# Layer 0 expert weight prefetch on the sync queue: new order and new waits for the loads of the first three experts

A Trainium2 kernel in raw Bass, reviewed for correctness before it was run.

## The reference

~~~python
import math
import jax, jax.numpy as jnp
from jax import lax
import numpy as np
D_MODEL = 1024
BATCH = 1
SEQ = 1024
DEPTH = 2
CHUNK = 64
N_MIXERS = 2
N_SB_LAYERS = (DEPTH + 1) // 2
N_CV_LAYERS = DEPTH // 2
SB_HEADS = 16
SB_HEAD_DIM = D_MODEL // SB_HEADS
Q_BLOCK = 128
CONV_WIDTH = 31
N_EXPERTS = 16
N_GROUPS = 4
EXPERTS_PER_GROUP = N_EXPERTS // N_GROUPS
TOP_K = 2
D_EXPERT = 512
EXPERT_BLOCK = 256
NORM_EPS = 1e-6
kernel_name = "hybrid_stickbreak_conformer_groupmoe"
def rms_norm(x, g):
    xf = x.astype(jnp.float32)
    y = xf * lax.rsqrt(jnp.mean(xf * xf, axis=-1, keepdims=True) + NORM_EPS)
    return (y * g.astype(jnp.float32)).astype(x.dtype)
def layer_norm(x, g, b):
    xf = x.astype(jnp.float32)
    mu = jnp.mean(xf, axis=-1, keepdims=True)
    var = jnp.mean(jnp.square(xf - mu), axis=-1, keepdims=True)
    y = (xf - mu) * lax.rsqrt(var + NORM_EPS) * g.astype(jnp.float32) + b.astype(jnp.float32)
    return y.astype(x.dtype)
def modulate(h, shift, scale):
    return h * (1 + scale[:, None, :]) + shift[:, None, :]
def stick_breaking_attention(q, k, v):
    S = q.shape[2]
    inv_sqrt_d = 1.0 / math.sqrt(q.shape[-1])
    outs = []
    for qb in range(S // Q_BLOCK):
        q0, q1 = qb * Q_BLOCK, (qb + 1) * Q_BLOCK
        qi = q[:, :, q0:q1]
        kj = k[:, :, :q1]
        vj = v[:, :, :q1]
        z = jnp.einsum('bhqd,bhkd->bhqk', qi, kj).astype(jnp.float32) * inv_sqrt_d
        t_idx = q0 + jnp.arange(Q_BLOCK)[:, None]
        s_idx = jnp.arange(q1)[None, :]
        mask = s_idx < t_idx
        log_beta = jax.nn.log_sigmoid(z)
        log_1m_beta = jnp.where(mask, jax.nn.log_sigmoid(-z), 0.0)
        acc = lax.cumsum(log_1m_beta, axis=3, reverse=True) - log_1m_beta
        a = jnp.where(mask, jnp.exp(log_beta + acc), 0.0)
        outs.append(jnp.einsum('bhqk,bhkd->bhqd', a.astype(v.dtype), vj))
    return jnp.concatenate(outs, axis=2)
def stick_breaking_mixer(h, w_qkv, w_o):
    B, S, D = h.shape
    qkv = (h @ w_qkv).reshape(B, S, 3, SB_HEADS, SB_HEAD_DIM)
    q = qkv[:, :, 0].transpose(0, 2, 1, 3)
    k = qkv[:, :, 1].transpose(0, 2, 1, 3)
    v = qkv[:, :, 2].transpose(0, 2, 1, 3)
    o = stick_breaking_attention(q, k, v).transpose(0, 2, 1, 3).reshape(B, S, D)
    return o @ w_o
def conformer_conv_module(h, w_in, b_in, w_dw, b_dw, ln_g, ln_b, w_out, b_out):
    D = h.shape[-1]
    u = h @ w_in + b_in
    u = u[..., :D] * jax.nn.sigmoid(u[..., D:])
    u = lax.conv_general_dilated(
        u, w_dw[:, None, :].astype(u.dtype),
        window_strides=(1,), padding=[(CONV_WIDTH - 1, 0)],
        dimension_numbers=('NWC', 'WIO', 'NWC'), feature_group_count=D) + b_dw
    u = jax.nn.silu(layer_norm(u, ln_g, ln_b))
    return u @ w_out + b_out
def route(hf, w_router, b_router):
    T = hf.shape[0]
    scores = jax.nn.sigmoid((hf @ w_router).astype(jnp.float32))
    sel = scores + b_router.astype(jnp.float32)
    sel_g = sel.reshape(T, N_GROUPS, EXPERTS_PER_GROUP)
    group_score = jnp.sum(lax.top_k(sel_g, TOP_K)[0], axis=-1)
    g = jnp.argmax(group_score, axis=-1)
    in_group = jnp.take_along_axis(sel_g, g[:, None, None], axis=1)[:, 0]
    _, local = lax.top_k(in_group, TOP_K)
    idx = g[:, None] * EXPERTS_PER_GROUP + local
    w = jnp.take_along_axis(scores, idx, axis=1)
    w = w / jnp.sum(w, axis=-1, keepdims=True)
    return idx.astype(jnp.int32), w
def moe_ffn(h, w_router, b_router, w_gate, w_up, w_down):
    B, S, D = h.shape
    T = B * S
    TK = T * TOP_K
    hf = h.reshape(T, D)
    idx, wts = route(hf, w_router, b_router)
    flat_e = idx.reshape(-1)
    flat_tok = jnp.repeat(jnp.arange(T, dtype=jnp.int32), TOP_K)
    flat_w = wts.reshape(-1)
    counts = jax.ops.segment_sum(jnp.ones((TK,), jnp.int32), flat_e, num_segments=N_EXPERTS)
    padded = (counts + EXPERT_BLOCK - 1) // EXPERT_BLOCK * EXPERT_BLOCK
    pad_end = jnp.cumsum(padded)
    pad_start = pad_end - padded
    start = jnp.cumsum(counts) - counts
    order = jnp.argsort(flat_e)
    se = flat_e[order]
    dest = pad_start[se] + (jnp.arange(TK, dtype=jnp.int32) - start[se])
    n_rows = TK + N_EXPERTS * EXPERT_BLOCK
    n_blk = n_rows // EXPERT_BLOCK
    row_tok = jnp.full((n_rows,), T, jnp.int32).at[dest].set(flat_tok[order])
    row_w = jnp.zeros((n_rows,), jnp.float32).at[dest].set(flat_w[order])
    blk_e = jnp.minimum(jnp.searchsorted(pad_end, jnp.arange(n_blk) * EXPERT_BLOCK, side='right'),
                        N_EXPERTS - 1).astype(jnp.int32)
    h_pad = jnp.concatenate([hf, jnp.zeros((1, D), hf.dtype)], axis=0)
    xb = h_pad[row_tok].reshape(n_blk, EXPERT_BLOCK, D)
    def expert_block(args):
        xe, e = args
        return (jax.nn.silu(xe @ w_gate[e]) * (xe @ w_up[e])) @ w_down[e]
    yb = lax.map(expert_block, (xb, blk_e)).reshape(n_rows, D)
    y = jnp.zeros((T + 1, D), yb.dtype).at[row_tok].add(yb * row_w[:, None].astype(yb.dtype))
    return y[:T].reshape(B, S, D)
def setup_inputs(seed: int = 0) -> dict:
    key = jax.random.key(seed)
    ks = jax.random.split(key, 24)
    D, F, E = D_MODEL, D_EXPERT, N_EXPERTS
    nrm = lambda k, shape, s: jax.random.normal(k, shape, jnp.float32) * s
    return {
        "x": nrm(ks[0], (BATCH, SEQ, D), 1.0),
        "c": nrm(ks[1], (BATCH, D), 1.0),
        "norm1_g": 1.0 + nrm(ks[2], (DEPTH, D), 0.02),
        "norm2_g": 1.0 + nrm(ks[3], (DEPTH, D), 0.02),
        "w_ada": nrm(ks[4], (DEPTH, D, 6 * D), 0.5 * D ** -0.5),
        "b_ada": nrm(ks[5], (DEPTH, 6 * D), 0.02),
        "sb_w_qkv": nrm(ks[6], (N_SB_LAYERS, D, 3 * D), D ** -0.5),
        "sb_w_o": nrm(ks[7], (N_SB_LAYERS, D, D), D ** -0.5),
        "cv_w_in": nrm(ks[8], (N_CV_LAYERS, D, 2 * D), D ** -0.5),
        "cv_b_in": nrm(ks[9], (N_CV_LAYERS, 2 * D), 0.02),
        "cv_w_dw": nrm(ks[10], (N_CV_LAYERS, CONV_WIDTH, D), CONV_WIDTH ** -0.5),
        "cv_b_dw": nrm(ks[11], (N_CV_LAYERS, D), 0.02),
        "cv_ln_g": 1.0 + nrm(ks[12], (N_CV_LAYERS, D), 0.02),
        "cv_ln_b": nrm(ks[13], (N_CV_LAYERS, D), 0.02),
        "cv_w_out": nrm(ks[14], (N_CV_LAYERS, D, D), D ** -0.5),
        "cv_b_out": nrm(ks[15], (N_CV_LAYERS, D), 0.02),
        "w_router": nrm(ks[16], (D, E), D ** -0.5),
        "b_router": nrm(ks[17], (E,), 0.01),
        "moe_w_gate": nrm(ks[18], (DEPTH, E, D, F), D ** -0.5),
        "moe_w_up": nrm(ks[19], (DEPTH, E, D, F), D ** -0.5),
        "moe_w_down": nrm(ks[20], (DEPTH, E, F, D), F ** -0.5),
        "final_g": 1.0 + nrm(ks[21], (D,), 0.02),
    }
def reference(x, c, norm1_g, norm2_g, w_ada, b_ada, sb_w_qkv, sb_w_o,
              cv_w_in, cv_b_in, cv_w_dw, cv_b_dw, cv_ln_g, cv_ln_b, cv_w_out, cv_b_out,
              w_router, b_router, moe_w_gate, moe_w_up, moe_w_down, final_g):
    cond = jax.nn.silu(c)
    for layer in range(DEPTH):
        mod = cond @ w_ada[layer] + b_ada[layer]
        sh1, sc1, g1, sh2, sc2, g2 = jnp.split(mod, 6, axis=-1)
        h = modulate(rms_norm(x, norm1_g[layer]), sh1, sc1)
        j = layer // N_MIXERS
        if layer % N_MIXERS == 0:
            y = stick_breaking_mixer(h, sb_w_qkv[j], sb_w_o[j])
        else:
            y = conformer_conv_module(h, cv_w_in[j], cv_b_in[j], cv_w_dw[j], cv_b_dw[j],
                                      cv_ln_g[j], cv_ln_b[j], cv_w_out[j], cv_b_out[j])
        x = x + g1[:, None, :] * y
        h = modulate(rms_norm(x, norm2_g[layer]), sh2, sc2)
        x = x + g2[:, None, :] * moe_ffn(h, w_router, b_router,
                                        moe_w_gate[layer], moe_w_up[layer], moe_w_down[layer])
    return rms_norm(x, final_g)
_drawn_inputs = setup_inputs
def setup_inputs(seed=0):
    import zlib
    import numpy as np
    out = dict(_drawn_inputs(seed))
    spreads = {}
    factors = {'cv_b_in': 4.233,
     'cv_b_dw': 3.283,
     'cv_ln_g': 3.633,
     'cv_ln_b': 4.353,
     'cv_b_out': 3.555,
     'final_g': 2.75}
    for name, (base, spread) in spreads.items():
        noise = np.random.default_rng([zlib.crc32(name.encode()), seed]).standard_normal(out[name].shape)
        drawn = base * np.exp(spread * noise) if base else spread * noise
        out[name] = __import__('jax').numpy.asarray(drawn.astype(out[name].dtype))
    for name, factor in factors.items():
        out[name] = (out[name] * factor).astype(out[name].dtype)
    return out
~~~

## The kernel before

This version passed the check below.

Parts that the change does not touch are left out, as marked.

~~~python
from contextlib import ExitStack
import concourse.bass as bass
from concourse import mybir
P = 128
T, D, F, E = 1024, 1024, 512, 16
HEADS, HD = 16, 64
TT, DC = T // P, D // P
GROUPS, EPG = 4, 4
CW = 31
EPS = 1e-6
PIECE = DC * 512
ADA = 12
FIRST_ADA = 4
REST_ADA = 2 * ADA - FIRST_ADA
ADA_GROUPS = REST_ADA // 4
GROUP_AFTER = (4, 7, 9, 12, 14)
UNIT = 32
QUARTERS = P // UNIT
MINBLK = 2
MAXBLK = 2 * T // UNIT + MINBLK * (E - 2)
TABLE = MAXBLK + 4
PARTS = 4
QUARTER = D // QUARTERS
FIRST = 5
TILES = (FIRST, TT - FIRST)
WIDTH = (P * FIRST, T - P * FIRST)
TAPS = 4
TAP_SETS = 8
SUMMED = [(0, 3), (1, 0), (1, 1), (1, 2), (1, 3)]
VECTOR = [(0, c) for c in (0, 1, 2, 4, 5, 6, 7)] + [(1, c) for c in range(4, DC)]
TURNED = [(0, 0), (0, 1), (0, 2), (0, 4), (0, 3), (0, 5), (0, 6), (0, 7),
          (1, 4), (1, 0), (1, 5), (1, 1), (1, 2), (1, 6), (1, 3), (1, 7)]
GATED_AT = {(0, 19): 1, (1, 6): 2, (1, 25): 3, (2, 12): 4, (2, 30): 5, (3, 27): 6, (4, 15): 7, (4, 26): 8, (5, 6): 9,
            (5, 17): 10, (6, 3): 11, (6, 19): 12, (7, 8): 13, (7, 16): 14, (7, 22): 15}
MEASURED_AT, SCALED_AT = (7, 15), (7, 18)
TURNED_AFTER = {2: 0, 4: 1, 6: 2, 7: 3, 8: 4, 10: 5, 12: 6, 14: 7}
SUMMED_AFTER = {5: 0, 10: 1, 11: 2, 12: 3}
def trunk(nc, x, c_col, b_ada, final_g, vec_cols, b_out, b_router, w_router, w_ada, w_qkv, w_o, w_in, w_out,
          w_gate_up, w_down, w_taps, out):
    f32, i32 = mybir.dt.float32, mybir.dt.int32
    ALU, ACT, AX = mybir.AluOpType, mybir.ActivationFunctionType, mybir.AxisListType
    ds = bass.ds
    mod_dram = nc.dram_tensor("mod_rows", (2 * 6 * D,), f32, kind="Internal").ap()
    h_dram = [nc.dram_tensor(f"h_rows{l}", (T, D), f32, kind="Internal").ap() for l in range(2)]
    y_dram = [nc.dram_tensor(f"expert_rows{l}", (MAXBLK * UNIT, D), f32, kind="Internal").ap() for l in range(2)]
    ctx = ExitStack()
    with ctx:
        def sb(name, shape, dt=f32):
            return ctx.enter_context(nc.sbuf_tensor(name, shape, dt))
        def sem(name):
            return ctx.enter_context(nc.semaphore(name))
# ... lines 52 to 99 left out
        UW = T + CW - 1
# ... lines 101 to 115 left out
        scT = oT[:, 0:2, :]
        hflat = hT[:, :, :].rearrange("p c t -> p (c t)")
        xg = [hflat[:, QUARTER * u:QUARTER * (u + 1)] for u in range(2)]
        xs = hflat[:, 768:768 + QUARTER]
        xs_c = xs.rearrange("p (c t) -> p c t", c=DC)
        xT = hflat[:, 512:768].rearrange("p (c t) -> p c t", c=DC)
        sg, ha, haT = hflat[:, 1024:1152], hflat[:, 1152:1280], hflat[:, 1280:1408]
        yo = [hflat[:, 1792 + QUARTER * u:1792 + QUARTER * (u + 1)] for u in range(2)]
        spare = kv[:, 3 * PIECE:4 * PIECE]
        wset = [[ring[:, 0, :], ring[:, 1, :]], [kv[:, 0:PIECE], kv[:, PIECE:2 * PIECE]],
                [hflat[:, DC * P * 4:DC * P * 8], spare]]
        wdown = [[ring[:, 2, D * f:D * (f + 1)] for f in range(QUARTERS)],
                 [kv[:, 2 * PIECE + D * f:2 * PIECE + D * (f + 1)] for f in range(QUARTERS)],
                 [bcA[:, :], bcB[:, :], oT[:, :, :].rearrange("p c t -> p (c t)"), pbuf[:, 0, 0:D]]]
        ygat = [kv[:, 2 * D * b:2 * D * (b + 1)].rearrange("p (k d) -> p k d", k=2) for b in range(4)]
        hots = hflat[:, 2304:2304 + TT * (3 * UNIT + TABLE)].bitcast(mybir.dt.bfloat16)
        low_hot, low_row, low_tile = (
            hots[:, 2 * TT * UNIT * k:2 * TT * UNIT * (k + 1)].rearrange("p (n s) -> p n s", s=UNIT) for k in range(3))
        high_hot = hots[:, 6 * TT * UNIT:6 * TT * UNIT + 2 * TT * TABLE].rearrange("p (n b) -> p n b", b=TABLE)
        def tmp(n, w=E):
            return spare[:, n * P:n * P + TT * w].rearrange("p (t e) -> p t e", t=TT)
        route_both, route_run, reset = (
            spare[:, n * P:n * P + E * (TT + 1)].rearrange("p (e t) -> p e t", t=TT + 1) for n in (24, 26, 28))
        ps = ctx.enter_context(nc.psum_tensor("ps", [P, 8 * 512], f32))
        def bank(b, n=1):
            return ps[:, 512 * b:512 * (b + n)]
        const_made, quarters_made = sem("const_made"), sem("quarters_made")
        x_loaded, cols_loaded = [sem(f"x_loaded{h}") for h in range(2)], sem("cols_loaded")
        cond_made = sem("cond_made")
        zeros_made = sem("zeros_made")
        ada_loaded = [sem(f"ada_loaded{u}") for u in range(2)]
        last_loaded = [sem(f"last_loaded{b}") for b in range(2)]
        first_cols_loaded, chunk_made = sem("first_cols_loaded"), sem("chunk_made")
        bias_loaded = [sem(f"bias_loaded{u}") for u in range(2)]
        row_stored = [sem(f"row_stored{u}") for u in range(2)]
        ada_used, ada_row, row_turned = sem("ada_used"), sem("ada_row"), sem("row_turned")
        bias_zeroed, ada_step, ada_summed, ada_reduced, row_kept = (
            sem("bias_zeroed"), sem("ada_step"), sem("ada_summed"), sem("ada_reduced"), sem("row_kept"))
        bc_loaded, gate_loaded, modc_loaded, modc_made = (sem("bc_loaded"), sem("gate_loaded"), sem("modc_loaded"),
                                                          sem("modc_made"))
        root_done = sem("root_done")
        sq_done, h_made, h_turned, h_kept, h_kept2 = (sem("sq_done"), sem("h_made"), sem("h_turned"), sem("h_kept"),
                                                      sem("h_kept2"))
        h_stored = [sem(f"h_stored{b}") for b in range(4)]
        at_loaded = [sem(f"at_loaded{k}") for k in range(3)]
        proj_done, proj_kept = sem("proj_done"), sem("proj_kept")
        z_done, sig_done, omega_done, scanned = sem("z_done"), sem("sig_done"), sem("omega_done"), sem("scanned")
        prob_made, prob_turned, probT_kept, av_done = (sem("prob_made"), sem("prob_turned"), sem("probT_kept"),
                                                       sem("av_done"))
        oT_kept, wo_done, wo_scaled, x_again, x_made = (sem("oT_kept"), sem("wo_done"), sem("wo_scaled"),
                                                        sem("x_again"), sem("x_made"))
        cv_loaded = [sem(f"cv_loaded{k}") for k in range(3)]
        values_done, gates_done, usig_done, u_done, conv_done = (
            sem("values_done"), sem("gates_done"), sem("usig_done"), sem("u_done"), sem("conv_done"))
        conv_turned, conv_kept, diag_made, taps_summed, taps_kept = (
            sem("conv_turned"), sem("conv_kept"), sem("diag_made"), sem("taps_summed"), sem("taps_kept"))
        ln_root, ln_scaled, bn_made, normed, turned_back, ln_done = (
            sem("ln_root"), sem("ln_scaled"), sem("bn_made"), sem("normed"), sem("turned_back"),
            sem("ln_done"))
        x_biased, shift_loaded = sem("x_biased"), [sem(f"shift_loaded{u}") for u in range(2)]
        out_done, out_kept, out_read, out_used = sem("out_done"), sem("out_kept"), sem("out_read"), sem("out_used")
        both = lambda name: [sem(f"{name}{l}") for l in range(2)]
        scT_made = both("scT_made")
        logits_done, score_done, picked, counted, hot_made = (
            both("logits_done"), both("score_done"), both("picked"), both("counted"), both("hot_made"))
        bounds_made, table_summed, table_made = both("bounds_made"), both("table_summed"), both("table_made")
        w_loaded = [[sem(f"w_loaded{s}{k}") for k in range(3)] for s in range(3)]
        warmed, idx_made, idx_next = sem("warmed"), both("idx_made"), both("idx_next")
        x_gathered = [[sem(f"x_gathered{l}{u}") for u in range(2)] for l in range(2)]
        x_turned, x_scaled, xT_kept = both("x_turned"), both("x_scaled"), both("xT_kept")
        up_done, silu_done, ha_made, haT_kept = both("up_done"), both("silu_done"), both("ha_made"), both("haT_kept")
        down_done, y_kept = both("down_done"), both("y_kept")
        stored = both("stored")
        y_gathered = [sem(f"y_gathered{b}") for b in range(4)]
        x_added, rows_stored = both("x_added"), both("rows_stored")
        y_stored = [[sem(f"y_stored{l}{u}") for u in range(2)] for l in range(2)]
        dve_step, g_loaded = sem("dve_step"), sem("g_loaded")
        final_made, out_stored = sem("final_made"), [sem(f"out_stored{b}") for b in range(2)]
        block = ctx.enter_context(nc.Block())
        MOD = [(0, 0, 1, 2), (0, 3, 4, 5), (1, 0, 1, 2), (1, 3, 4, 5), (0, 3, 4, 5), (1, 3, 4, 5)]
        def set_of(e):
            return e % 3 if e < E - 1 else 1
        def pieces_before(l, e):
            return l * sum(set_of(o) == set_of(e) for o in range(E)) + sum(set_of(o) == set_of(e) for o in range(e))
        def qk_bank(n):
            return 0 if n % 2 else 6
        PAIRS = TT * DC
        def turn_chunks(qb):
            return 1 if qb < TT // 2 else 2
        def chunks_before(g):
            return sum(turn_chunks(h // HEADS) for h in range(g))
        def z_of(p, u):
            qb = p // DC
            return bank(2 * u + p % 2) if qb < TT // 2 else bank(2 * u, 2)
        def wo_bank(qb, half):
            return bank(7) if qb < TT - 1 else bank(2 + half)
        def turn_bank(n, t):
            if n == 1:
                return 4 * (t % 2)
            return (2, 4, 2, 4, 2, 0, 2, 0)[t] if n == 3 else (0, 2, 0, 2, 4, 2, 4, 2)[t] if n == 0 else 0 if t == TT - 1 else 2 * (t % 2)
        def logits_bank(l, half):
            return 4 + half if l else 7 - half
        def turned_there(n, t):
            return max([k for k in range(t) if turn_bank(n, k) == turn_bank(n, t)], default=-1)
        def gates_bank(i):
            return (4, 6, 2)[2 * i % 3]
        def values_bank(i):
            return (4, 6, 2)[(2 * i + 1) % 3]
        def parts(h, b):
            return ps[:, 512 * b:512 * (b + 2 - h)].rearrange("p (b t) -> p b t", t=512)[
                :, :, 0:WIDTH[h] // (2 - h)]
        def in_parts(h, ap):
            return ap.rearrange("p (b t) -> p b t", b=2 - h)
        def back_bank(g):
            return (4, 6)[g % 2] if g < FIRST else 0
        def out_bank(t, half):
            return bank((2 if t < FIRST else 6) + half)
        def shifted(n, q):
            w = WIDTH[SUMMED[n][0]] + TAPS * (TAP_SETS - 1)
            if n == 0:
                return pflat[:, w * q:w * (q + 1)] if q < 3 else bcA[:, 0:w]
            if n % 2:
                return pflat[:, w * q:w * (q + 1)]
            return (bcA, bcB)[q // 2][:, w * (q % 2):w * (q % 2 + 1)]
        tap_set = oT[:, :, :].rearrange("p c t -> p (c t)")
        def sums_bank(n):
            return (0, 3, 7, 5, 3)[n]
        def reduced_after(cc):
            return sum(cc >= after for after in GROUP_AFTER)
        def mod_row(l, j):
            return mod_dram[(6 * l + j) * D:(6 * l + j + 1) * D].partition_broadcast(P)
        def mod_quarter(l, j, q):
            at = (6 * l + j) * D + QUARTER * q
            return mod_dram[at:at + QUARTER].rearrange("(c r) -> r c", r=UNIT)
        def mod_col(l, j):
            return mod_dram[(6 * l + j) * D:(6 * l + j + 1) * D].rearrange("(c p) -> p c", p=P)
        def xtile(t):
            return xq[:, t, :, :].rearrange("p c j -> p (c j)")
        @block.sync
        def _(sp):
            sp.dma_start(cols[:, :], vec_cols).then_inc(cols_loaded, 16)
            sp.dma_start(wr[:, :, :], w_router).then_inc(cols_loaded, 16)
            sp.dma_start(brt[:, :], b_router.partition_broadcast(P)).then_inc(cols_loaded, 16)
            def load_x(h):
                tiles = slice(TT // 2 * h, TT // 2 * (h + 1))
                sp.dma_start(xq[:, tiles, :, :].rearrange("p t c j -> p t (c j)"),
                             x[P * TT // 2 * h:P * TT // 2 * (h + 1), :].rearrange("(t p) d -> p t d", p=P)
                             ).then_inc(x_loaded[h], 16)
            load_x(0)
            for n in range(FIRST_ADA - 1):
                sp.dma_start(ada_first[n], w_ada[n]).then_inc(at_loaded[(n + 2) % 3], 16)
            for b in range(2):
                cs = slice(PIECE // 2 * b, PIECE // 2 * (b + 1))
                sp.dma_start(ada_first[3][:, cs], w_ada[3][:, cs]).then_inc(last_loaded[b], 16)
            for j in range(8):
                if j < 3:
                    sp.wait_ge(ada_used, (2, 3, 4)[j])
                else:
                    sp.wait_ge(proj_done, (4, 8, 12, 16, 32)[j - 3])
                if j == 0:
                    sp.dma_start(ring[:, 0, 0:D], w_qkv[0][:, 0:D]).then_inc(first_cols_loaded, 16)
                    load_x(1)
                    sp.dma_start(ring[:, 0, D:PIECE], w_qkv[0][:, D:PIECE]).then_inc(at_loaded[0], 16)
                else:
                    sp.dma_start(ring[:, j % 3, :], w_qkv[j] if j < 6 else w_o[j - 6]).then_inc(at_loaded[j % 3], 16)
                if j == 2:
                    for u in range(2):
                        sp.dma_start(vslot[u], w_ada[FIRST_ADA + u]).then_inc(ada_loaded[u], 16)
                if 2 <= j <= 4:
                    with sp.Fori(*((1, 4), (4, 7), (7, REST_ADA // 2))[j - 2]) as i:
                        for u in range(2):
                            sp.wait_ge(ada_summed, 2 * i + u - 1)
                            sp.dma_start(vslot[u], w_ada[ds(2 * i + u + FIRST_ADA, 1)].rearrange("a p n -> (a p) n")
                                         ).then_inc(ada_loaded[u], 16)
            for l in range(2):
                sp.wait_ge(stored[l], 16)
            def part(ap, q):
                return ap[:, PIECE // PARTS * q:PIECE // PARTS * (q + 1)]
            def load_gate_up(s, k, src):
                for q in range(PARTS):
                    sp.dma_start(part(wset[s][k], q), part(src, q)).then_inc(w_loaded[s][k], 16)
            def load_down(s, src):
                for f in range(QUARTERS):
                    sp.dma_start(wdown[s][f], src[:, D * f:D * (f + 1)]).then_inc(w_loaded[s][2], 16)
            def first_expert(l, e, k):
                if k == 2:
                    load_down(e, w_down[l * E + e])
                else:
                    load_gate_up(e, k, w_gate_up[2 * (l * E + e) + k])
            def experts(l):
                sp.wait_ge(score_done[l], 1)
                first_expert(l, 2, 0)
                for b in range(4):
                    sp.wait_ge(h_stored[b], 16 * TT // 4 * (l + 1))
                first_expert(l, 2, 2)
                sp.wait_ge(x_turned[l], 1)
                first_expert(l, 2, 1)
                with sp.Fori(1, E // 3) as i:
                    for s in range(3):
                        ends = sp.value_load(bounds[0:1, ds(3 * i + s - 2, 1)], min_val=1, max_val=MAXBLK)
                        sp.wait_ge(up_done[l], ends)
                        for k in range(2):
                            load_gate_up(s, k, w_gate_up[ds(6 * i + 2 * s + 2 * l * E + k, 1)].rearrange("a p n -> (a p) n"))
                        sp.wait_ge(down_done[l], ends)
                        load_down(s, w_down[ds(3 * i + s + l * E, 1)].rearrange("a p n -> (a p) n"))
                ends = sp.value_load(bounds[0:1, E - 2:E - 1], min_val=1, max_val=MAXBLK)
                sp.wait_ge(up_done[l], ends)
                for k in range(2):
                    load_gate_up(1, k, w_gate_up[2 * (l * E + E - 1) + k])
                sp.wait_ge(down_done[l], ends)
                load_down(1, w_down[l * E + E - 1])
            sp.wait_ge(av_done, PAIRS)
            sp.wait_ge(sq_done, 2 * TT - 1)
            first_expert(0, 0, 2)
            sp.wait_ge(wo_done, 2 * TT)
            for k in range(2):
                first_expert(0, 0, k)
            sp.wait_ge(h_turned, 2 * TT)
            for b in range(4):
                sp.wait_ge(h_stored[b], 16 * TT // 4)
            for k in range(3):
                first_expert(0, 1, k)
            experts(0)
            sp.dma_start(w_tap, w_taps).then_inc(cols_loaded, 16)
            def load_shifted(n):
                h, c = SUMMED[n]
                sp.wait_ge(u_done, DC * h + c + 1)
                if n:
                    sp.wait_ge(taps_summed, max(1, n - 1))
                if n == 2:
                    sp.wait_ge(conv_turned, TURNED.index(SUMMED[0]) + 1)
                for j in range(TAPS):
                    w = WIDTH[h] + TAPS * (TAP_SETS - 1) - j // 3
                    for q in range(QUARTERS):
                        sp.dma_start(shifted(n, q)[32 * j:32 * j + 32, 0:w],
                                     u_all[32 * q:32 * q + 32, c, WIDTH[0] * h + j:WIDTH[0] * h + j + w]
                                     ).then_inc(shift_loaded[n and 1 - n % 2], 16)
            for j in range(10):
                if j == 5:
                    load_shifted(0)
                if j == 7:
                    for n in (1, 2, 3):
                        load_shifted(n)
                if j == 8:
                    load_shifted(4)
                if j >= 3:
                    sp.wait_ge(gates_done if j % 2 else values_done, 2 * (j - 1) if j % 2 else 2 * (j - 2))
                src = w_in[j % 4] if j < 8 else w_out[j - 8]
                for q in range(PARTS):
                    sp.dma_start(part(ring[:, j % 3, :], q), part(src, q)).then_inc(cv_loaded[j % 3], 16)
            sp.wait_ge(turned_back, 2 * TT)
            sp.wait_ge(x_biased, 1)
            first_expert(1, 0, 1)
            for k in range(2):
                first_expert(1, 1, k)
            sp.wait_ge(out_done, 2 * TT)
            for k in (0, 2):
                first_expert(1, 0, k)
            sp.wait_ge(out_used, FIRST)
            first_expert(1, 1, 2)
            experts(1)
            ends = sp.value_load(bounds[0:1, E:E + 1], min_val=1, max_val=MAXBLK)
            sp.wait_ge(down_done[1], ends)
            sp.dma_start(bcA[:, :], final_g.partition_broadcast(P)).then_inc(g_loaded, 16)
            for t in range(TT):
                sp.wait_ge(final_made, t + 1)
                sp.dma_start(out[t * P:(t + 1) * P, :], pbuf[:, t % 2, 0:D]).then_inc(out_stored[t % 2], 16)
            for b in range(2):
                sp.wait_ge(out_stored[b], 16 * TT // 2)
        @block.gpsimd
        def _(pool):
            nc.gpsimd.memset(ident[:, :], 0.0)
            nc.gpsimd.memset(upper[:, :], 1.0)
            nc.gpsimd.memset(ones[:, :], 1.0)
            nc.gpsimd.memset(maskb[:, :], 0.0)
            nc.gpsimd.memset(eps[:, :], EPS)
            nc.gpsimd.memset(quarter_of[:, :], 3.0)
            nc.gpsimd.memset(identb[:, :], 0.0)
            nc.gpsimd.memset(cond_wide, 0.0)
            nc.gpsimd.memset(pbuf[:, :, D:D + 2], 1.0).then_inc(const_made, 1)
            pool.wait_ge(const_made, 1)
            nc.gpsimd.affine_select(out=ident[:, :], in_=ident[:, :], compare_op=ALU.not_equal, fill=1.0, base=0,
                                    pattern=[[-1, P]], channel_multiplier=1)
            nc.gpsimd.affine_select(out=maskb[:, :], in_=maskb[:, :], compare_op=ALU.is_gt, fill=-1e30, base=0,
                                    pattern=[[-1, P]], channel_multiplier=1)
            for q in (3, 2, 1):
                nc.gpsimd.affine_select(out=quarter_of[:, :], in_=quarter_of[:, :], compare_op=ALU.is_ge,
                                        fill=float(q - 1), base=-UNIT * q, pattern=[[0, 1]], channel_multiplier=1
                                        ).then_inc(quarters_made, 1)
                pool.wait_ge(quarters_made, 4 - q)
            nc.gpsimd.affine_select(out=identb[:, :], in_=identb[:, :], compare_op=ALU.not_equal, fill=1.0, base=0,
                                    pattern=[[-1, P]], channel_multiplier=1)
            nc.gpsimd.affine_select(out=upper[:, :], in_=upper[:, :], compare_op=ALU.is_gt, fill=0.0, base=0,
                                    pattern=[[1, P]], channel_multiplier=-1).then_inc(const_made, 1)
            for n, (pattern, base, mul, width) in enumerate((([[P, TT]], 0, 1, TT), ([[0, TT], [-1, GROUPS]], GROUPS, 0,
                                                              TT * GROUPS), ([[0, TT], [-1, E]], E, 0, TT * E))):
                if n:
                    pool.wait_ge(dve_step, n)
                nc.gpsimd.iota(iota_i[:, 0:width], pattern=pattern, base=base, channel_multiplier=mul).then_inc(
                    const_made, 1)
            def load_modc(n):
                l, shift, scale, gate = MOD[n]
                with nc.allow_non_contiguous_dma("a vector by its chunks, to columns"):
                    for k, j in enumerate((shift, scale)):
                        if n >= 4:
                            for q in range(QUARTERS):
                                pool.dma_start(modc[UNIT * q:UNIT * (q + 1), n, k, :],
                                               mod_quarter(l, j, q)).then_inc(modc_loaded, 16)
                        else:
                            pool.dma_start(modc[:, n, k, :], mod_col(l, j)).then_inc(modc_loaded, 16)
            def load_gate(l, j):
                pool.dma_start(bcC[:, :], mod_row(l, j)).then_inc(gate_loaded, 16)
            def load_gate_quarters(l, j):
                for q in range(QUARTERS):
                    at = (6 * l + j) * D + QUARTER * q
                    pool.dma_start(bcC[UNIT * q:UNIT * (q + 1), 0:QUARTER],
                                   mod_dram[at:at + QUARTER].partition_broadcast(UNIT)).then_inc(gate_loaded, 16)
            def store_h(n, t):
                pool.wait_ge(h_made, TT * n + t + 1)
                pool.dma_start(h_dram[n // 2][t * P:(t + 1) * P, :], hrow(n, t)).then_inc(h_stored[t % 4], 16)
            pool.wait_ge(bias_zeroed, 1)
            def store_rows(g):
                pool.wait_ge(row_kept, g + 1)
                for k in range(4):
                    m = FIRST_ADA + 4 * g + k
                    pool.dma_start(mod_dram[512 * m:512 * (m + 1)].unsqueeze(0), ada_out[32 * k:32 * k + 1, g % 2, :]
                                   ).then_inc(row_stored[g % 2], 16)
            for n in range(REST_ADA):
                if n >= 2:
                    pool.wait_ge(ada_summed, n - 1)
                pool.dma_start(bias[0:1, n % 2, :], b_ada[:, 512 * (FIRST_ADA + n):512 * (FIRST_ADA + n + 1)]
                               ).then_inc(bias_loaded[n % 2], 16)
                if n >= 5 and n % 4 == 1:
                    store_rows(n // 4 - 1)
            store_rows(ADA_GROUPS - 1)
            for u in range(2):
                pool.wait_ge(row_stored[u], 64 * ((ADA_GROUPS + 1 - u) // 2))
            for n in range(1, 6):
                load_modc(n)
            load_gate(0, 2)
            for qb in range(TT):
                if qb:
                    pool.wait_ge(x_made, 2 * qb)
                pool.dma_start(bcB[:, :], x[qb * P:(qb + 1) * P, :]).then_inc(x_again, 16)
                if qb in (3, 4):
                    if qb == 3:
                        pool.wait_ge(zeros_made, 1)
                    pool.dma_start(y_dram[qb - 3][MINBLK * E * UNIT:, :].rearrange("(b p) d -> p b d", p=P),
                                   ring[:, 2, 0:D].unsqueeze(1).to_broadcast([P, (MAXBLK - MINBLK * E) * UNIT // P, D])).then_inc(
                                       stored[qb - 3], 16)
            def moe(l):
                for b in range(4):
                    pool.wait_ge(h_stored[b], 16 * TT // 4 * (l + 1))
                nc.gpsimd.memset(idx_now[:, :], 0).then_inc(idx_made[l], 1)
                pool.wait_ge(score_done[l], 1)
                pool.wait_ge(idx_made[l], 1)
                pool.indirect_dma_start(
                    out=xg[0], out_offset=None, in_=h_dram[l].rearrange("t (q d) -> (t q) d", q=QUARTERS),
                    in_offset=bass.IndirectOffsetOnAxis(ap=idx_now[:, 0:1], axis=0)).then_inc(warmed, 16)
                pool.wait_ge(warmed, 16 * l + 16)
                pool.wait_ge(table_made[l], 1)
                def gather(u):
                    pool.indirect_dma_start(
                        out=xg[u], out_offset=None, in_=h_dram[l].rearrange("t (q d) -> (t q) d", q=QUARTERS),
                        in_offset=bass.IndirectOffsetOnAxis(ap=idx_now[:, u:u + 1], axis=0)).then_inc(x_gathered[l][u], 16)
                for u in range(2):
                    nc.gpsimd.tensor_copy(idx_now[:, u:u + 1], slot_tok[:, u:u + 1]).then_inc(idx_made[l], 1)
                    pool.wait_ge(idx_made[l], u + 2)
                    gather(u)
                pairs = pool.value_load(bounds[0:1, E + 1:E + 2], min_val=1, max_val=MAXBLK // 2)
                with pool.Fori(0, pairs) as i:
                    for u in range(2):
                        pool.wait_ge(x_turned[l], 2 * i + u + 1)
                        nc.gpsimd.tensor_copy(idx_now[:, u:u + 1],
                                              slot_tok[:, ds(2 * i + u + 2, 1)]).then_inc(idx_next[l], 1)
                        pool.wait_ge(table_made[l], 1)
                        pool.wait_ge(idx_next[l], 2 * i + u + 1)
                        gather(u)
                pool.wait_ge(rows_stored[l], 1)
                for t in range(TT):
                    if t >= 4:
                        pool.wait_ge(x_added[l], t - 3)
                    for k in range(2):
                        pool.indirect_dma_start(
                            out=ygat[t % 4][:, k, :], out_offset=None, in_=y_dram[l],
                            in_offset=bass.IndirectOffsetOnAxis(ap=dest[:, k, t:t + 1], axis=0)
                        ).then_inc(y_gathered[t % 4], 16)
            for t in range(TT - 1):
                store_h(1, t)
            nc.gpsimd.iota(iota_i[:, :], pattern=[[1, P]], base=0, channel_multiplier=0).then_inc(const_made, 1)
            pool.wait_ge(x_made, 2 * TT)
            store_h(1, TT - 1)
            load_gate_quarters(0, 5)
            moe(0)
            load_gate(1, 2)
            def make_taps(n):
                c = SUMMED[n][1]
                shape = [P, QUARTERS * TAP_SETS, 32]
                nc.gpsimd.tensor_tensor(tap_set.rearrange("p (s m) -> p s m", m=32),
                                        fold.unsqueeze(1).to_broadcast(shape),
                                        w_tap[:, 32 * c:32 * c + 32].unsqueeze(2).to_broadcast(shape),
                                        ALU.mult).then_inc(diag_made, 1)
            pool.wait_ge(cols_loaded, 64)
            pool.wait_ge(diag_made, 1)
            pool.wait_ge(h_made, 3 * TT)
            make_taps(0)
            for n in range(1, len(SUMMED)):
                pool.wait_ge(taps_summed, n)
                make_taps(n)
            pool.wait_ge(values_done, 2 * DC)
            pool.dma_start(b_gated, b_out.partition_broadcast(P)).then_inc(bc_loaded, 16)
            for t in range(TT):
# ... lines 528 to 532 left out
        def _(act):
# ... lines 534 to 548 left out
            def norm_keep(n, t):
                act.wait_ge(h_turned, TT * n + t + 1)
                for c in range(4):
                    ins = nc.scalar.activation(hT[:, c, t * P:(t + 1) * P],
# ... lines 553 to 564 left out
            for h in range(2):
# ... lines 566 to 569 left out
                for t in range(TT // 2 * h, TT // 2 * (h + 1)):
# ... lines 571 to 573 left out
                    else:
                        act.wait_ge(h_turned, t + 1)
                        nc.scalar.activation(hT[:, 0:4, t * P:(t + 1) * P],
                                             bank(turn_bank(0, t)).rearrange("p (c j) -> p c j", c=4), ACT.Copy
# ... lines 578 to 731 left out
            def keep_out(n):
                act.wait_ge(out_done, n + 1)
                nc.scalar.activation(xt[0][:, n // 2, 512 * (n % 2):512 * (n % 2) + 512], out_bank(n // 2, n % 2),
                                     ACT.Copy).then_inc(out_kept, 1)
            act.wait_ge(h_turned, 3 * TT)
            for i in range(1, 2 * DC):
                gate(i)
# ... lines 739 to 817 left out
        def _(dve):
# ... lines 819 to 823 left out
            V = nc.vector
# ... lines 825 to 829 left out
            def norm_scale(n, t):
# ... lines 831 to 838 left out
                if t >= 4 and n != 1:
                    dve.wait_ge(h_turned, TT * n + t - 3)
                    if n == 3:
                        dve.wait_ge(h_stored[t % 4], 16 * (TT // 4 + t // 4))
                V.tensor_scalar(hrow(n, t), xtile(t), rstd[:, t:t + 1], None, ALU.mult).then_inc(h_made, 1)
            def norm_keep(n, t):
                dve.wait_ge(h_turned, TT * n + t + 1)
                for c in range(4, DC):
                    ins = V.tensor_scalar(hT[:, c, t * P:(t + 1) * P], bank(turn_bank(n, t) + 1)[:, (c - 4) * P:(c - 3) * P],
# ... lines 848 to 857 left out
            def keep_raw(t):
                dve.wait_ge(h_turned, t + 1)
                V.tensor_copy(hT[:, 4:8, t * P:(t + 1) * P],
                              bank(turn_bank(0, t) + 1).rearrange("p (c j) -> p c j", c=4)).then_inc(h_kept2, 1)
# ... lines 862 to 882 left out
            V.memset(oT[:, :, :], 0.0).then_inc(bias_zeroed, 1)
            dve.wait_ge(h_turned, TT)
            def sum_pieces(g, first=False):
                if not first:
# ... lines 887 to 945 left out
            def moe(l):
# ... lines 947 to 966 left out
                V.memset(bounds[:, :], 0).then_inc(y_kept[l], 1)
                dve.wait_ge(score_done[l], 1)
                dve.wait_ge(cols_loaded, 48)
                score = bank(6)[:, 0:TT * 32].rearrange("p (t e) -> p t e", t=TT)[:, :, 0:E]
# ... lines 971 to 1052 left out
                def scale_rows(b, u, gathers, first=False):
                    dve.wait_ge(x_gathered[l][u], 16 * gathers)
                    if not first:
                        dve.wait_ge(xT_kept[l], b)
                    V.transpose(xs, xg[u]).then_inc(x_turned[l], 1)
                    dve.wait_ge(x_turned[l], b + 1)
                    V.tensor_tensor(xs_c, xs_c, scaled, ALU.mult).then_inc(x_scaled[l], 1)
                def move_rows(b):
# ... lines 1061 to 1238 left out
        def _(pe):
# ... lines 1240 to 1258 left out
            def turn(n, t):
# ... lines 1260 to 1262 left out
                for c in range(DC):
                    ins = nc.tensor.transpose(bank(turn_bank(n, t), 2)[:, c * P:(c + 1) * P],
                                              hrow(n, t)[:, c * P:(c + 1) * P], ident[:, :])
                ins.then_inc(h_turned, 1)
            def turned(n, t):
                pe.wait_ge(h_kept, TT * n + t + 1)
# ... lines 1269 to 1414 left out
            def moe(l):
                pe.wait_ge(scT_made[l], 2)
                for half in range(2):
                    ins = nc.tensor.transpose(bank(6)[:, P * half:P * half + P], scT[:, half, :], ident[:, :])
                ins.then_inc(score_done[l], 1)
                pe.wait_ge(picked[l], 1)
                mm(bank(5)[:, P:P + E], ones[:, :], route_run[:, :, TT], start=True, stop=True)
# ... lines 1422 to 1618 left out
def kernel(**inputs):
# ... lines 1620 to 1667 left out
    for name, v in data.items():
        v = np.ascontiguousarray(v)
        arrays[f"in_{name}"] = v
        args.append(nc.dram_tensor(f"in_{name}", v.shape, mybir.dt.from_np(v.dtype), kind="ExternalInput").ap())
    out = nc.dram_tensor("out_x", (T, D), mybir.dt.float32, kind="ExternalOutput").ap()
# ... lines 1673 to 1676 left out
~~~

## The change

The change starts the weight loads of layer 0's second expert earlier, so that they overlap the end of attention and the second norm. The down weights go to `kv[:, 2 * PIECE:3 * PIECE]` once attention has finished with the values. The first gate/up piece goes to `kv[:, 0:PIECE]` once the first four normed tiles are turned and stored, and the second piece follows after the other four. The third expert of layer 0 moves back behind `x_turned`, so that its loads do not delay the routing and the first gather.

~~~diff
--- before.py
+++ after.py
@@ -302,15 +302,20 @@
                     load_down(e, w_down[l * E + e])
                 else:
                     load_gate_up(e, k, w_gate_up[2 * (l * E + e) + k])
             def experts(l):
-                sp.wait_ge(score_done[l], 1)
-                first_expert(l, 2, 0)
-                for b in range(4):
-                    sp.wait_ge(h_stored[b], 16 * TT // 4 * (l + 1))
-                first_expert(l, 2, 2)
-                sp.wait_ge(x_turned[l], 1)
-                first_expert(l, 2, 1)
+                if l:
+                    sp.wait_ge(score_done[l], 1)
+                    first_expert(l, 2, 0)
+                    for b in range(4):
+                        sp.wait_ge(h_stored[b], 16 * TT // 4 * (l + 1))
+                    first_expert(l, 2, 2)
+                    sp.wait_ge(x_turned[l], 1)
+                    first_expert(l, 2, 1)
+                else:
+                    sp.wait_ge(x_turned[l], 1)
+                    for k in range(3):
+                        first_expert(l, 2, k)
                 with sp.Fori(1, E // 3) as i:
                     for s in range(3):
                         ends = sp.value_load(bounds[0:1, ds(3 * i + s - 2, 1)], min_val=1, max_val=MAXBLK)
                         sp.wait_ge(up_done[l], ends)
@@ -326,16 +331,20 @@
                 load_down(1, w_down[l * E + E - 1])
             sp.wait_ge(av_done, PAIRS)
             sp.wait_ge(sq_done, 2 * TT - 1)
             first_expert(0, 0, 2)
+            first_expert(0, 1, 2)
             sp.wait_ge(wo_done, 2 * TT)
             for k in range(2):
                 first_expert(0, 0, k)
+            sp.wait_ge(h_turned, TT + 4)
+            for b in range(4):
+                sp.wait_ge(h_stored[b], 16)
+            first_expert(0, 1, 0)
             sp.wait_ge(h_turned, 2 * TT)
             for b in range(4):
                 sp.wait_ge(h_stored[b], 16 * TT // 4)
-            for k in range(3):
-                first_expert(0, 1, k)
+            first_expert(0, 1, 1)
             experts(0)
             sp.dma_start(w_tap, w_taps).then_inc(cols_loaded, 16)
             def load_shifted(n):
                 h, c = SUMMED[n]
~~~

## The check

The check is the build for the chip, then a run in the instruction-level simulator with its race detector on. The run must end, and the outputs must be finite and agree with the reference within bounds. The ways it can end:

A. it passes
B. a data race: two accesses to the same memory (SBUF, PSUM or DRAM) that nothing orders, a PSUM bank conflict among them
C. a semaphore race: a wait that different increments can meet, or an increment or clear that is not ordered with a wait and can change what the wait sees
D. deadlock or hang: instructions wait on each other for ever, whether the build finds the cycle, the simulator stops, or the run times out
E. NaN or inf turns up in an output or on the way
F. wrong values: finite, but they differ from the reference by more than the check allows
G. a read of memory that was never written or still holds another tile's data, or an access out of bounds
H. the build refuses the kernel: no space, an operand or instruction that the hardware rules do not allow, or a check of the builder such as low-precision accumulation
I. the chip stops the program with an error

## The review, before the run

**Third expert, layer 0.** All three pieces now wait for `sp.wait_ge(x_turned[l], 1)`. That increment is DVE's first `V.transpose(xs, xg[u])`, which waits for `x_gathered`. The gather comes after Pool's waits for `h_stored` at 32 and for `score_done` and `table_made`. The new wait therefore implies the two it replaces.

- `wset[2][0]` is `hflat[:, 4096:8192]`. `hots` takes 8 * (96 + 96) = 1536 columns from 2304 and ends at 3840, so the two do not overlap.
- `scT`, inside `oT`, has been read by PE before `score_done`.
- `spare` keeps the wait it had.

These loads are safe.

**Counts on `w_loaded`.** Each (set, piece) pair has its own semaphore and still receives four increments of 16 per load. Only the order between different semaphores changes, so consumer counts are unaffected.

**Deadlock.** `h_turned` at `TT + 4` is met on the way to `2 * TT`, which the queue already waited for at this place. The first `x_turned` needs no expert weights, and the old code also waited for it before entering the loop. No cycle appears.

**Down weights of expert 1.** `first_expert(0, 1, 2)` writes `kv[:, 8192:12288]` after `av_done` reaches `PAIRS` = 64, when PE has finished the attention-value products. The old code also had `h_turned` and `h_stored` in front of this load. The early start needs that range to hold no normed row and no scratch of the last square. `sq_done` at `2 * TT - 1` does not cover the last square. The definitions are not shown, so some risk of a data race remains.

**First gate/up piece of expert 1.** `kv[:, 0:4096]` has room for four rows of 1024, and the new waits fit tiles 0 to 3 living there. PE's reads are covered by `h_turned` at `TT + 4`, because PE turns tiles in order. The other reader is Pool's DMA in `store_h(1, t)`, and its only cover is the new `sp.wait_ge(h_stored[b], 16)`.

This wait deserves the least trust. `store_h` increments `h_stored[t % 4]`, so tiles 0 and 4 share `h_stored[0]`, tiles 1 and 5 share `h_stored[1]`, and so on. The wait names 16, but the phase delivers 32 to each semaphore.

It is sound only if store `b + 4` cannot begin to increment before store `b` has finished. Three places could order the two stores:

- Pool runs `for t in range(TT - 1): store_h(1, t)`. Each call waits only for `h_made` and issues the DMA without waiting for an earlier store.
- DVE's visible slot-reuse guard is `if t >= 4 and n != 1`, so for `n == 1` tile 4 waits for neither `h_turned` nor `h_stored`.
- SP's wait on `h_turned` says nothing about a DMA.

Stores 0 and 4 can therefore be in flight together. The Trainium skill's page "DMA: Bandwidth & Descriptors" says that a DMA's 16 increments come from engines that finish independently. It adds that a wait on a semaphore shared by two in-flight DMAs can be met by a mixture. Ten increments from store 0 and six from store 4 reach 16 while part of tile 0 is still being read. The weight load then overwrites that part, and wrong rows go to `h_dram`.

The old wait at 32 needed all increments of both stores and had no such ambiguity. For `n == 3`, the visible guard `16 * (TT // 4 + t // 4)` holds back the next tile and hence its store. Elsewhere the kernel gives buffers in flight separate semaphores: `last_loaded[b]`, `row_stored[u]`, `y_gathered[b]`, `out_stored[b]`. The new wait breaks that discipline, and a race detector that follows increments should report it.

**Second gate/up piece of expert 1.** It keeps the waits for `h_turned` at 16 and `h_stored` at 32, so it is safe. Shapes, dtypes, PSUM banks and arithmetic are untouched.

The kernel passes only if the detector treats DMAs of one queue as completing in order. If it reports the memory conflict before the semaphore, the letter would be B.

Chances: A 20%, B 14%, C 60%, D 1%, E 1%, F 2%, G 1%, H 1%, I 0%.

Forecast: C

## The result

The version failed with a semaphore race.

~~~text
SemaphoreRace: SP (I-186) waits for semaphore $135 h_stored0 >= 16, which can be met by Pool (I-1130) (incremented it to 16) and also by Pool (I-1138) (incremented it to 32): on hardware the wait may pass after either.
~~~

## The repair

A later version passed the same check. Against the failing version:

~~~diff
--- before.py
+++ after.py
@@ -330,26 +330,23 @@
                 sp.wait_ge(down_done[l], ends)
                 load_down(1, w_down[l * E + E - 1])
             sp.wait_ge(av_done, PAIRS)
             sp.wait_ge(sq_done, 2 * TT - 1)
             first_expert(0, 0, 2)
             first_expert(0, 1, 2)
             sp.wait_ge(wo_done, 2 * TT)
             for k in range(2):
                 first_expert(0, 0, k)
-            sp.wait_ge(h_turned, TT + 4)
-            for b in range(4):
-                sp.wait_ge(h_stored[b], 16)
-            first_expert(0, 1, 0)
             sp.wait_ge(h_turned, 2 * TT)
             for b in range(4):
                 sp.wait_ge(h_stored[b], 16 * TT // 4)
-            first_expert(0, 1, 1)
+            for k in range(2):
+                first_expert(0, 1, k)
             experts(0)
             sp.dma_start(w_tap, w_taps).then_inc(cols_loaded, 16)
             def load_shifted(n):
                 h, c = SUMMED[n]
                 sp.wait_ge(u_done, DC * h + c + 1)
                 if n:
                     sp.wait_ge(taps_summed, max(1, n - 1))
                 if n == 2:
                     sp.wait_ge(conv_turned, TURNED.index(SUMMED[0]) + 1)
~~~

## Which parts matter

Each of these was run through the same check:

- only the part of the repair at lines 339 to 342 (from `sp.wait_ge(h_turned, TT + 4)`) of the failing version: deadlocked ("DeadlockException: Deadlock detected! / simulate(): machine quiescent with 6 timeline(s) still parked — deadlock: /   core 0 I-14847: parked on SemWait { wait: SyncWait { sync_type: semaphore, id: 233, ant_name: Some("down_done0"), wait_mode: sem_ge_reg, wait_value: None, wait_reg: Some("SP_tmp_load_bounds_210") }, receive_overhead_ns: 0 }")
- only the part of the repair at lines 346 to 346 (from `first_expert(0, 1, 1)`) of the failing version: failed with a semaphore race, as before

## Why

**The fault.** The change adds `sp.wait_ge(h_stored[b], 16)` for each `b` in front of `first_expert(0, 1, 0)`. In `store_h`, each store adds 16 on `h_stored[t % 4]`. In the second norm of layer 0, `store_h(1, t)` runs for `t` from 0 to 7, so each of the four semaphores receives two stores, 32 in all. `h_stored[0]` is shared by tiles 0 and 4.

The wait is meant to say that tile 0 has been stored, but it asks for half of a total that two DMAs supply. Nothing visible orders store 4 after the end of store 0, or after SP's wait.

- `store_h` waits only for `h_made` and then starts the DMA.
- Pool goes through `for t in range(TT - 1):` without waiting for an earlier store. It reaches that loop only after its waits on `x_made` up to 14, so rows may already be ready and stores can follow each other closely.
- The visible guard in `norm_scale`, `if t >= 4 and n != 1`, exempts `n == 1`.
- `sp.wait_ge(h_turned, TT + 4)` concerns PE's reads, not a DMA.

**The message.** It names `h_stored0 >= 16` on SP, met by one Pool instruction that raised it to 16 and another that raised it to 32. Among the visible lines, only the new wait uses 16 on this semaphore; the others use 32, 48 or 64. The first increment of `h_stored[0]` comes from tile 0 and the second from tile 4. Each store is one wait and one DMA, so four stores make eight instructions, which fits I-1130 and I-1138. If some of the later DMA's increments land before all of tile 0's, the wait can pass before tile 0's store is complete.

**The repair.** The part at lines 339 to 342 removes the `TT + 4` wait, the four waits at 16 and the early load. That removes the race: alone, it produced a deadlock and no race report. The wait that remains is `16 * TT // 4`, which is 32. It needs both stores in full, so the order in which they finish does not matter. This is a cure, at the price of the early load.

The part at line 346 does not touch the race; alone, it failed as before. It is needed because the first part also deletes the only `first_expert(0, 1, 0)`. `for k in range(2):` puts that load back behind the wait at 32.

**The deadlock of the partial run.** Without piece 0, `w_loaded[1][0]` misses its first 64. SP is parked on `down_done0` against a value loaded from `bounds`, so it stands in `experts(0)`, later in its queue than the place of the missing load. The next load into `wset[1][0]` is also inside `experts(0)`, behind a wait on `up_done`. The likely holder is the engine that needs expert 1's piece 0 and so never raises `down_done` far enough. Its code is left out, and only one of six parked timelines is printed, so the exact trip is not settled.

**What played no part.** The early `first_expert(0, 1, 2)` and the later loads of the third expert remain in the version that passed. The `TT + 4` wait was not tried without the waits at 16; it counts a different semaphore and the message does not name it.

**Not settled.** Whether the weight load really overwrites a row still being stored depends on `hrow`, whose definition is left out. Giving the first four stores semaphores of their own might keep the early load; not run.

## On a chip

It may do harm on a chip: the Trainium skill's page "DMA: Bandwidth & Descriptors" reports that when two DMAs in flight share a semaphore, a wait can pass on a mixture of their increments before the earlier one has landed. SP could then start the weight load into `kv[:, 0:PIECE]` while a store is still unfinished. If a stored row lies there, which the code shown does not settle, wrong rows could go to `h_dram`.

## The review in hindsight

The review was right, and the deciding step was to set the wait against the phase's total: "The wait names 16, but the phase delivers 32 to each semaphore." It then looked for anything that held back store `b + 4` and closed the three candidates with lines of code. The tool named exactly such a pair on `h_stored0`.

One supporting line went unused. Pool's store loop stands after the loop that waits on `x_made` up to 14, so the stores start late and may start close together, which makes the overlap likelier than the review argued.

The doubt about the early down weights, "so some risk of a data race remains", was fair with `hrow` left out. The repaired version keeps that load and passed. The 14% for B rested on that doubt and on which conflict the tool would report first, neither of which the visible code could settle.

## What to carry to other kernels

When a wait on a DMA semaphore is lowered to an intermediate count, list every DMA that increments that semaphore and ask whether the later ones are held back until the earlier one, or the wait itself, is done. A wait for the full total of all DMAs that can increment the semaphore before the wait passes does not depend on their order; a wait for part of it does. A wait on another engine's progress does not by itself show that a DMA is complete; it does when that progress itself came, directly or through other waits, after a wait for that DMA. When a faulty wait is taken out together with the load behind it, put the load back elsewhere, or its consumers may wait for ever.
